# A change to a kernel

A Trainium2 kernel in raw Bass. Each change is traced through the code before it is run; then its result is given, and at the end why.

## The inputs

From the reference program:

~~~python
D_MODEL = 1024
BATCH = 1
SEQ = 1024
DEPTH = 1
CONV_WIDTH = D_MODEL
CONV_K = 3
N_Q_HEADS = 16
N_KV_HEADS = 4
HEAD_DIM = 64
ATTN_WIDTH = N_Q_HEADS * HEAD_DIM
KV_WIDTH = N_KV_HEADS * HEAD_DIM
WINDOW = 128
BLOCK = 128
N_BRANCHES = 2
EPS = 1e-6
NEG_INF = -1e30
IN_SIZES = (CONV_WIDTH, CONV_WIDTH, CONV_WIDTH, CONV_WIDTH,
            ATTN_WIDTH, KV_WIDTH, KV_WIDTH, ATTN_WIDTH,
            N_BRANCHES * D_MODEL)
IN_COLS = sum(IN_SIZES)
SPLIT_POINTS = tuple(int(c) for c in np.cumsum(IN_SIZES)[:-1])
N_MEM = 256
MIX_WIDTH = D_MODEL
POOL_WIDTH = MIX_WIDTH // 2
POOL_GROUPS = 4
POOL_GROUP_DIM = POOL_WIDTH // POOL_GROUPS
POOL_WINDOWS = (2, 4, 8, 16)
GLA_VALUE_WIDTH = MIX_WIDTH - POOL_WIDTH
GLA_KEY_WIDTH = GLA_VALUE_WIDTH // 2
GLA_HEADS = 4
GLA_DK = GLA_KEY_WIDTH // GLA_HEADS
GLA_DV = GLA_VALUE_WIDTH // GLA_HEADS
GLA_GATE_RANK = 16
GLA_GATE_NORMALIZER = 16.0
GLA_CHUNK = 64
OFF_Q = POOL_WIDTH
OFF_K = OFF_Q + GLA_KEY_WIDTH
XATTN_HEADS = 4
def setup_inputs(seed=0):
    out = dict(first_inputs(seed))
    for name, value in second_inputs(seed + 1).items():
        if name != "x":
            out[name + "_2"] = value
    return out
def setup_inputs(seed=0):
    import zlib
    import numpy as np
    out = dict(_drawn_inputs(seed))
    spreads = {}
    factors = {'q_norm_g': 8.0,
     'k_norm_g': 8.0,
     'sinks': 25.643,
     'gate_b': 8.0,
     'gk_b_2': 3.309,
     'gla_norm_w_2': 3.01,
     'norm_xattn_w_2': 8.0,
     'norm_mem_w_2': 7.201,
     'ffn_conv_b_2': 46.766,
     'norm_ffn_w_2': 8.0}
    for name, (base, spread) in spreads.items():
        noise = np.random.default_rng([zlib.crc32(name.encode()), seed]).standard_normal(out[name].shape)
        drawn = base * np.exp(spread * noise) if base else spread * noise
        out[name] = __import__('jax').numpy.asarray(drawn.astype(out[name].dtype))
    for name, factor in factors.items():
        out[name] = (out[name] * factor).astype(out[name].dtype)
    return out
~~~

## The kernel

This version passes the check below. Parts that the changes do not touch are left out, as marked.

~~~python
from contextlib import ExitStack
from itertools import accumulate
import concourse.bass as bass
from concourse import mybir
F32 = mybir.dt.float32
F32R = mybir.dt.float32r
U32 = mybir.dt.uint32
ALU = mybir.AluOpType
ACT = mybir.ActivationFunctionType
AX_X = mybir.AxisListType.X
P = 128
D = 1024
S = 1024
KT = D // P
HALF = 512
# ... lines 16 to 18 left out
V_C, B_C, C_C, Z_C, Q_C, K_C, V_A, Z_A, G_A, G_B = 0, 8, 16, 24, 32, 40, 42, 44, 52, 60
HEADS, KV, DH = 16, 4, 64
MEM = 256
POOL_WINDOWS = (2, 4, 8, 16)
CHUNK = 64
XHEADS, XD = 4, 256
FF = 2816
FF_TILES = FF // P
FF_GROUPS = (8, 8, 6)
Q_TILES = (2, 3, 4, 5, 6, 7, 10, 11)
# ... lines 29 to 36 stand in the diff
UNIT_END = tuple(accumulate(UNIT_STEPS))
def unit_at(step):
    u = next(u for u in range(UNITS) if UNIT_END[u] >= step)
    return u, 2 * (step - UNIT_END[u] + UNIT_STEPS[u]) <= UNIT_STEPS[u]
HALVES_DONE = [unit_at(KT * (m + 1)) for m in range(2 * FILL_IN)]
# ... lines 42 to 48 stand in the diff
T_P = T_WO + 8
T_GL = T_P + 4
T_QK = T_GL + 1
T_V = T_QK + 4
T_R = T_V + 4
T_W2P = T_R + 4
T_WO2 = T_W2P + 8
# ... lines 56 to 103 left out
def hybrid_then_mixer_kernel(nc, x, norm_g, w_in, conv_w, q_norm_g, k_norm_g, sinks, w_conv_out, w_attn_out,
# ... lines 105 to 109 left out
    with ctx:
# ... lines 111 to 117 left out
        A, B, C, DD, E = (base0 + n * BIG for n in range(5))
        WRING = base0 + 5 * BIG
# ... lines 120 to 127 left out
        whi = [at(f"whi{n}", [P, KT, P], F32R, WRING + (2 + n) * wbytes) for n in range(2)]
        wlo = [at(f"wlo{n}", [P, KT, P], F32R, WRING + (4 + n) * wbytes) for n in range(2)]
# ... lines 130 to 166 left out
        TMP = top[0]
# ... lines 168 to 173 left out
        fill = [at(f"filler{n}", [P, S], F32, a) for n, a in enumerate((TMP, TMP + 4 * S, E + 24576, E + 28672))]
# ... lines 175 to 179 left out
        xss, xroot, xinv = (at(name, [P, NB], F32, TMP + 13824 + 32 * n)
                            for n, name in enumerate(("x_square_sums", "x_root", "x_inverse")))
# ... lines 182 to 216 left out
        cbx = [at(f"c_form_term{n}", [P, HALF], F32, a) for n, a in enumerate((TMP + 12352, late - 1536))]
        cu2 = at("conv_u", [P, 2, S + 2], F32, TMP)
        cvb = at("c_form_v", [P, HALF], F32, late - 1536)
        tv = at("conv_result", [P, S], F32, E + 28672)
        zg = at("o_gate", [P, S], F32, TMP + 8224)
# ... lines 222 to 227 left out
        gate = [at(f"gate{n}", [P, S], F32, a) for n, a in enumerate((TMP + 8224, TMP))]
        h1 = at("h1", [P, HALF], F32, TMP + 12352)
        A, B, C, DD, E = C, DD, E, A, B
# ... lines 231 to 262 left out
        rth = [at(f"r_tanh{n}", [P, HALF], F32, at_) for n, at_ in enumerate((TMP + 12 * S, TMP + 8 * S))]
        go = [at(f"go{n}", [P, 4, P], F32, at_)
              for n, at_ in enumerate((TMP + 10 * S, E + 14336, TMP + 8 * S))]
# ... lines 266 to 278 left out
        xroot3, xpos, xneg = (at(name, [P, NB], F32, TMP + 12 * S + 32 * n)
                              for n, name in enumerate(("x3_root", "x3_inverse", "x3_minus_inverse")))
# ... lines 281 to 299 left out
        bx = [at(f"form_term{n}", [P, HALF], F32, a) for n, a in enumerate((TMP + 12352, late - 1536))]
# ... lines 301 to 309 left out
        y = at("y", [P, NB, D], F32, B)
        gfin = at("gfin", [P, D], F32, C)
        ojunk = at("out_squares", [P, NB, P], F32, C + 4 * D)
        HB = NB // 2
        osq = at("out_square_sums", [P, NB, KT], F32, C + 8 * D)
        osum, oroot, oinv = (at(name, [P, NB], F32, C + 8 * D + 1024 + 32 * n)
                             for n, name in enumerate(("out_sum", "out_root", "out_inverse")))
        def by_half(a):
            return a.rearrange("p (m q) n -> p q m n", q=2)
        bank = [ctx.enter_context(nc.psum_tensor(f"bank{n}", [P, 2, HALF], F32)) for n in range(4)]
        def ps(n):
            return bank[n // 2][:, n % 2, :]
        s_par1 = sem("first_params_loaded")
        s_par = sem("params_loaded")
        s_par2 = sem("later_params_loaded")
        s_x = [sem(f"x_loaded{n}") for n in range(4)]
        s_const = sem("consts_built")
        s_w = [sem(f"weights_loaded{n}") for n in range(2)]
        s_whi = sem("weights_hi")
        s_wlo = sem("weights_lo")
        s_acc = sem("acc_ready")
        s_free = sem("acc_free")
# ... lines 332 to 451 left out
        s_c = sem("form_results")
        s_tap0 = sem("ffn_first_tap")
        s_tap = sem("ffn_conv_done")
# ... lines 455 to 463 left out
        V_BANKS = (4, 5, 4, 5)
        SUM_BANKS = (4, 6)
        ring = list(range(15)) + ["r0", 15, "r1"]
        CONSTS, LATE_CONSTS = 16, 35
        def tiles(w):
            return w.rearrange("(k p) (t n) -> p k t n", p=P, n=P)
        w1 = tiles(w_in[0])
# ... lines 471 to 483 stand in the diff
        vo_spill = nc.dram_tensor("mem_v_out_spill", [P, KT * KT * P], F32).ap()\
            .rearrange("p (f k n) -> p f k n", f=KT, k=KT)
        f_spill = nc.dram_tensor("ffn_spill", [P, FF_TILES * S], F32).ap().rearrange("p (t s) -> p t s", t=FF_TILES)
        LASTP = FORM_PAIRS - 1
        C_LAST = C_PAIRS - 1
        C_PAIR = [16 * ((T_YB + 1 - n) // 2 + 1) for n in range(2)]
        W_PAIR = [16 * ((T_DN + 1 - n) // 2 + 1 + C_PAIRS) for n in range(2)]
        BRAW0, BU0, AS0, AHI0, M0, CP0, R0 = 16, 8, 4 * C_PAIRS, 7 * C_PAIRS, 7 * C_PAIRS + 1, 3 * C_PAIRS, 4 * C_PAIRS
# ... lines 492 to 520 left out
        def _(sp):
            def load(t, slot, src):
                if not isinstance(t, int) or t >= 2:
                    sp.wait_ge(s_wlo, t - 1)
                k = src.shape[1]
                sp.dma_start(wraw[slot][:, 0:k, :], src).then_inc(s_w[slot], 16)
            def loads(t0, n, *srcs):
                m = len(srcs)
                with sp.Fori(0, n // m) as i:
                    for j, (w, c, step) in enumerate(srcs):
                        load(m * i + (t0 + j), (t0 + j) % 2, w[:, :, bass.ds(i * step + c, 1), :]
# ... lines 532 to 536 left out
            load(0, 0, w1[:, :, K_C, :])
            load_x(0)
            load_x(1)
            load(1, 1, w1[:, :, K_C + 1, :])
            load_x(2)
            load_x(3)
            for f in range(KT):
                sp.wait_ge(s_xc, f + 5)
                sp.dma_start(spill_v[:, f, :], xt32[:, f, :]).then_inc(s_spill, 16)
            for t in range(2, T_F):
# ... lines 547 to 557 stand in the diff
            load_conv(0, 0)
            sp.wait_ge(s_wlo, T_YB)
            load_conv(0, 1)
            wa, wc = tiles(w_attn_out[0]), tiles(w_conv_out[0])
            for p in range(C_PAIRS):
                sp.wait_ge(s_as, 4 * p + 4)
                sp.wait_ge(s_alo, 7 * p + 3)
                if p < C_LAST:
                    load_conv(p + 1, 0)
                else:
                    load(T_YB, T_YB % 2, wa[:, :, 0, :])
# ... lines 569 to 571 left out
                else:
                    load(T_YB + 1, (T_YB + 1) % 2, wa[:, :, 1, :])
            for n in range(2, 8):
                load(T_YB + n, (T_YB + n) % 2, wa[:, :, n, :])
# ... lines 576 to 585 left out
            load(T_GL, T_GL % 2, w2g[:, :, 0, :])
# ... lines 587 to 592 left out
            for j in range(len(X_TILES) + KT):
                t = T_XQ + j
                if j < len(X_TILES):
# ... lines 596 to 603 left out
                    else:
                        load(t, t % 2, {"q": wq, "k": wkv, "v": wkv[:, :, KT:, :]}[kind][:, :, n, :])
                else:
# ... lines 607 to 609 left out
                    load(t, t % 2, vo_spill[:, f, :, :])
# ... lines 611 to 624 left out
            def next_pair(p, stored=None, last=False):
                sp.wait_ge(s_as, 4 * p + (AS0 + 4))
                sp.wait_ge(s_alo, 7 * p + (AHI0 + 3))
                if last:
                    load(T_DN, T_DN % 2, wd[:, :, 0, :])
# ... lines 630 to 634 left out
                if last:
                    load(T_DN + 1, (T_DN + 1) % 2, wd[:, :, 1, :])
# ... lines 637 to 640 left out
            for n in range(PLAIN):
                load(T_FF + 2 * n, G0, gate_of(n))
                load(T_FF + 2 * n + 1, G1, gate_of(n + FF_TILES))
# ... lines 644 to 656 left out
            for r, done in enumerate((3, 3, 4, 7)):
# ... lines 658 to 664 left out
            load(T_DN + 2, T_DN % 2, wd[:, :, 2, :])
            store_f(FF_TILES - 1)
            load(T_DN + 3, (T_DN + 1) % 2, wd[:, :, 3, :])
# ... lines 668 to 685 left out
        def _(pool):
            built = Tally(pool, s_const)
            built.link(pool.memset(ident[:, :], 0.0))
            built.link(pool.affine_select(out=ident[:, :], in_=ident[:, :], compare_op=ALU.not_equal, fill=1.0,
# ... lines 690 to 699 left out
            built.link(pool.affine_select(out=mask_rest[:, :], in_=mask_rest[:, :], compare_op=ALU.is_gt, fill=NEG,
                                          base=0, pattern=[[1, 2 * P]], channel_multiplier=-1))
            built.link(pool.affine_select(out=mask_rest[:, :], in_=mask_rest[:, :], compare_op=ALU.is_ge, fill=NEG,
# ... lines 703 to 726 left out
            def store_filler(j):
                pool.wait_ge(s_free, 2 * (T_F + j) + 2)
                pool.dma_start(fill_spill[:, j, :], fill[j % 4][:, :]).then_inc(FILLED[j % 4], 16)
# ... lines 730 to 742 left out
            for u in range(UNITS):
                for m in range(1, 2 * FILL_IN, 2):
# ... lines 745 to 749 left out
                    load_x_again(0)
            load_x_again(1)
            store_filler(FILL_IN)
            store_o(NB - 1)
            load_x_again(2)
            for j in range(FILL_IN + 1, FILLERS):
                store_filler(j)
# ... lines 757 to 771 stand in the diff
                    q, f = 64 * (h % 2), 2 * g + h // 2
                    pool.dma_start(o32[q:q + 64, f:KT:4, :], o_parts[g, :, h:KT:4, :]).then_inc(OB, 16)
            for n in range(4):
                pool.wait_ge(FILLED[n], RING)
            for p in range(C_PAIRS + 1):
# ... lines 777 to 786 stand in the diff
            for f in range(KT):
                pool.dma_start(ycraw[:, f, :], conv_spill[:, f, :]).then_inc(s_conv_back[f], 16)
            for n in range(2, 2 * KT):
                load_gate(n)
            built.link(pool.memset(cmask[:, :], 1.0))
            built.link(pool.affine_select(out=cmask[:, :], in_=cmask[:, :], compare_op=ALU.is_ge, fill=0.0,
                                          base=0, pattern=[[1, P]], channel_multiplier=-1))
            built.link(pool.memset(cmask[0:CHUNK, CHUNK:P], 0.0))
# ... lines 795 to 820 left out
            for j, (kind, n) in enumerate(X_TILES):
# ... lines 822 to 829 left out
        def _(pe):
            def each(sem, base):
                return lambda k, h: None if h else (sem, base + k + 1)
            def dense(t, slot, hi, lo, k_tiles=KT, ready=None, free=None):
                pe.wait_ge(s_wlo, t + 1)
                for h in range(2):
                    pe.wait_ge(s_free, 2 * t + (h - 3 if free is None else free[h]))
                    acc = ps(2 * slot + h)
                    for k in range(k_tiles):
                        if ready is not None and ready(k, h) is not None:
                            pe.wait_ge(*ready(k, h))
                        xh, xl = hi[:, k, h * HALF:(h + 1) * HALF], lo[:, k, h * HALF:(h + 1) * HALF]
                        pe.matmul(acc, whi[slot][:, k, :], xh, start=(k == 0), stop=False)
                        pe.matmul(acc, whi[slot][:, k, :], xl, start=False, stop=False)
                        last = pe.matmul(acc, wlo[slot][:, k, :], xh, start=False, stop=(k == k_tiles - 1))
# ... lines 845 to 854 left out
            def ring_bank(user):
# ... lines 856 to 858 left out
                if at_ >= 4:
# ... lines 860 to 862 left out
                    elif before >= KT:
                        pe.wait_ge(s_xc, before - 3)
                    elif before % 2:
# ... lines 866 to 881 left out
            def key_step(t, n):
# ... lines 883 to 885 left out
                xh, xl = (x[:, k, h * HALF:(h + 1) * HALF] for x in (xhi, xlo))
                pe.matmul(ps(2 * t + h), whi[t][:, k, :], xh, start=(k == 0), stop=False)
                pe.matmul(ps(2 * t + h), whi[t][:, k, :], xl, start=False, stop=False)
                last = pe.matmul(ps(2 * t + h), wlo[t][:, k, :], xh, start=False, stop=(k == KT - 1))
# ... lines 890 to 945 left out
            for t in range(3, T_F):
# ... lines 947 to 985 left out
                for kb in range(2):
                    pe.matmul(ps(3), vst[:, b + kb, g, :], pthi[:, kb, :], start=(kb == 0), stop=False)
                    last = pe.matmul(ps(3), vst[:, b + kb, g, :], ptlo[:, kb, :], start=False, stop=(kb == 1))
                last.then_inc(s_o, 1)
            def filler(first, end):
                for step in range(first, end):
                    m, k = step // KT, step % KT
                    t, slot, h = T_F + m // 2, (T_F + m // 2) % 2, m % 2
                    if k == 0:
                        pe.wait_ge(s_wlo, t + 1)
                        pe.wait_ge(s_free, 2 * T_F + m - 2)
                    xh, xl = (x[:, k, h * HALF:(h + 1) * HALF] for x in (xhi, xlo))
                    pe.matmul(ps(m % 3), whi[slot][:, k, :], xh, start=(k == 0), stop=False)
                    pe.matmul(ps(m % 3), whi[slot][:, k, :], xl, start=False, stop=False)
                    last = pe.matmul(ps(m % 3), wlo[slot][:, k, :], xh, start=False, stop=(k == KT - 1))
                    if k == KT - 1:
                        last.then_inc(s_acc, 1)
            for u in range(UNITS):
                if u == 2:
                    pe.wait_ge(s_qvar, 2)
                if u >= 2:
                    turn(u - 2)
                if u >= 3:
                    weigh(u - 3)
                filler(UNIT_END[u] - UNIT_STEPS[u], UNIT_END[u])
# ... lines 1011 to 1019 left out
            filler(FILL_IN * FILL_STEPS, (FILL_IN + 1) * FILL_STEPS)
            turn(UNITS - 1)
            weigh(UNITS - 2)
            filler((FILL_IN + 1) * FILL_STEPS, (FILL_IN + 2) * FILL_STEPS)
            weigh(UNITS - 1)
            filler((FILL_IN + 2) * FILL_STEPS, FILLERS * FILL_STEPS)
            pe.wait_ge(s_sf, UNITS)
            pe.wait_ge(s_od, UNITS)
            for n in range(2 * C_PLAIN):
                t = T_X + n
                dense(t, t % 2, xhi, xlo, free=(-2, -1) if n == 0 else (-2, -1) if n == 1 else None)
            def conv_product(a, b, to, p, q, inc=1):
# ... lines 1032 to 1040 left out
                for k in range(CHK):
                    if p == 0 and b == "t4":
                        pe.wait_ge(s_klo, FORM0 + 12 + k + 1)
                    xh, xl = cform_of(b, k)
                    pe.matmul(o, cahi[a][:, k, :], xh, start=(k == 0 and not onto), stop=False, skip_group_check=True)
                    pe.matmul(o, cahi[a][:, k, :], xl, start=False, stop=False, skip_group_check=True)
                    last = pe.matmul(o, calo[a][:, k, :], xh, start=False, stop=(k == CHK - 1), skip_group_check=True)
                last.then_inc(s_m, inc)
            def conv_step(p, q):
# ... lines 1050 to 1059 left out
                else:
                    if p:
                        pe.wait_ge(s_c, 4 * p - 2)
# ... lines 1063 to 1065 left out
                pe.wait_ge(s_c, 4 * p + 1)
                conv_product("s4", "b22", "z", p, q)
            conv_product("a11", "b11", "x", 0, 0)
            for p in range(C_PAIRS):
                conv_step(p, p % 2)
            for n in range(8):
                if n == 1:
                    pe.wait_ge(s_c, 4 * C_LAST + 2)
# ... lines 1074 to 1088 left out
            for h in range(2):
                pe.wait_ge(s_free, 2 * T_GL + (h - 3))
                for k in range(KT):
                    for n, x in enumerate((x2hi, x2lo)):
                        last = pe.matmul(ps(2 * slot + h)[0:32, :], whi[slot][:, k, 0:32],
# ... lines 1094 to 1122 left out
            def last_r_steps(h, steps):
                t, slot = T_W2P - 1, (T_W2P - 1) % 2
                for k in steps:
                    xh, xl = (x[:, k, h * HALF:(h + 1) * HALF] for x in (x2hi, x2lo))
                    pe.matmul(ps(2 * slot + h), whi[slot][:, k, :], xh, start=(k == 0), stop=False)
                    pe.matmul(ps(2 * slot + h), whi[slot][:, k, :], xl, start=False, stop=False)
                    last = pe.matmul(ps(2 * slot + h), wlo[slot][:, k, :], xh, start=False, stop=(k == KT - 1))
# ... lines 1130 to 1190 left out
            def part(t, h, acc, hi, lo, sem, value, steps=range(4)):
                slot = t % 2
                pe.wait_ge(s_wlo, t + 1)
                for k in steps:
                    pe.wait_ge(sem, value if value else k + 1)
                    xh, xl = hi[:, k, h * HALF:(h + 1) * HALF], lo[:, k, h * HALF:(h + 1) * HALF]
                    pe.matmul(acc, whi[slot][:, k, :], xh, start=(k == 0), stop=False)
                    pe.matmul(acc, whi[slot][:, k, :], xl, start=False, stop=False)
                    last = pe.matmul(acc, wlo[slot][:, k, :], xh, start=False, stop=(k == 3))
# ... lines 1200 to 1249 left out
            def mem_tile(t, slot):
# ... lines 1251 to 1253 left out
                for k in range(KT):
                    pe.matmul(acc, whi[slot][:, k, :], mthi[:, k, :], start=(k == 0), stop=False)
                    pe.matmul(acc, whi[slot][:, k, :], mtlo[:, k, :], start=False, stop=False)
                    last = pe.matmul(acc, wlo[slot][:, k, :], mthi[:, k, :], start=False, stop=(k == KT - 1))
                last.then_inc(s_acc, 2)
            def mem_v_out(t, slot, n):
# ... lines 1260 to 1262 left out
                for a in range(2):
                    pe.wait_ge(s_free, 2 * t + (a - 3))
                    for k in range(2):
                        vh, vl = (w[:, 2 * h + k, a * P:(a + 1) * P] for w in (mvhi, mvlo))
                        wh, wl = (w[slot][:, 4 * k:4 * k + 4, :].rearrange("p b n -> p (b n)") for w in (whi, wlo))
# ... lines 1268 to 1271 left out
            def x_tile(j):
# ... lines 1273 to 1276 left out
                elif kind == "o":
# ... lines 1278 to 1322 left out
            def first_out(h):
# ... lines 1324 to 1326 left out
                for k in range(KT):
                    if k == 6:
                        pe.wait_ge(s_x_pt_lo, 14 + 2 * h)
                    xh, xl = xphi[:, k, h * HALF:(h + 1) * HALF], xplo[:, k, h * HALF:(h + 1) * HALF]
                    pe.matmul(ps(2 * slot + h), whi[slot][:, k, :], xh, start=(k == 0), stop=False)
                    pe.matmul(ps(2 * slot + h), whi[slot][:, k, :], xl, start=False, stop=False)
                    last = pe.matmul(ps(2 * slot + h), wlo[slot][:, k, :], xh, start=False, stop=(k == KT - 1))
# ... lines 1334 to 1354 left out
            def form_product(a, b, to, p, q, inc=1):
# ... lines 1356 to 1361 left out
                for k in range(HK):
                    if first and b == "t4":
                        pe.wait_ge(s_xlo, 36 + k + 1)
                    xh, xl = form_of(b, k)
                    pe.matmul(o, ahi[a][:, k, :], xh, start=(k == 0 and not onto), stop=False, skip_group_check=True)
                    pe.matmul(o, ahi[a][:, k, :], xl, start=False, stop=False, skip_group_check=True)
                    last = pe.matmul(o, alo[a][:, k, :], xh, start=False, stop=(k == HK - 1), skip_group_check=True)
                last.then_inc(s_m, inc)
            def form_step(p, q, first=False, last=False):
# ... lines 1371 to 1379 left out
                else:
                    if not first:
                        pe.wait_ge(s_c, 4 * p + (R0 - 2))
# ... lines 1383 to 1385 left out
                pe.wait_ge(s_c, 4 * p + (R0 + 1))
# ... lines 1387 to 1394 left out
            def down_tile(t, slot, n0):
                pe.wait_ge(s_wlo, t + 1)
                for h in range(2):
                    pe.wait_ge(s_free, 2 * t + (h - 3))
                    for k in range(8):
                        pe.wait_ge(s_ffn_lo, n0 + k + 1)
                        xh, xl = fhi[n0 + k][:, h * HALF:(h + 1) * HALF], flo[n0 + k][:, h * HALF:(h + 1) * HALF]
                        pe.matmul(ps(2 * slot + h), whi[slot][:, k, :], xh, start=(k == 0), stop=False)
                        pe.matmul(ps(2 * slot + h), whi[slot][:, k, :], xl, start=False, stop=False)
                        last = pe.matmul(ps(2 * slot + h), wlo[slot][:, k, :], xh, start=False, stop=(k == 7))
                    last.then_inc(s_acc, 1)
            def first_down_tile():
                slot = T_DN % 2
                pe.wait_ge(s_wlo, T_DN + 1)
                for ks in (range(0, 6), range(6, 8)):
                    for h in range(2):
                        for k in ks:
                            pe.wait_ge(s_ffn_lo, k + 1)
                            xh, xl = fhi[k][:, h * HALF:(h + 1) * HALF], flo[k][:, h * HALF:(h + 1) * HALF]
                            pe.matmul(ps(2 * slot + h), whi[slot][:, k, :], xh, start=(k == 0), stop=False)
                            pe.matmul(ps(2 * slot + h), whi[slot][:, k, :], xl, start=False, stop=False)
                            last = pe.matmul(ps(2 * slot + h), wlo[slot][:, k, :], xh, start=False, stop=(k == 7))
# ... lines 1417 to 1438 left out
            def last_steps(n):
                t, h, slot = T_LAST + n, n // KT, (T_LAST + n) % 2
                for k in range(FF_GROUPS[-1]):
# ... lines 1442 to 1444 left out
                    xh, xl = fhi[m][:, h * HALF:(h + 1) * HALF], flo[m][:, h * HALF:(h + 1) * HALF]
                    pe.matmul(ps(2 * slot + h), whi[slot][:, k, :], xh, start=(k == 0), stop=False)
                    pe.matmul(ps(2 * slot + h), whi[slot][:, k, :], xl, start=False, stop=False)
                    last = pe.matmul(ps(2 * slot + h), wlo[slot][:, k, :], xh, start=False,
# ... lines 1449 to 1458 left out
        def _(act):
            def split(t, slot):
                pairs = (C_PAIRS if t >= T_YB else 0) + (FORM_PAIRS if t >= T_DN else 0)
# ... lines 1462 to 1465 left out
                act.activation(whi[slot][:, 0:n, 0:m], wraw[slot][:, 0:n, 0:m], ACT.Copy).then_inc(s_whi, 1)
            def split_at(i, m, t0):
                slot = t0 % 2
                act.wait_ge(s_w[slot], i * (8 * m) + 16 * (t0 // 2 + 1 + C_PAIRS))
                act.wait_ge(s_acc, i * (2 * m) + 2 * (t0 - 1))
                act.activation(whi[slot][:, :, :], wraw[slot][:, :, :], ACT.Copy).then_inc(s_whi, 1)
# ... lines 1472 to 1568 left out
            for t in range(2, T_F):
# ... lines 1570 to 1572 left out
                if t + 2 <= T_F:
# ... lines 1574 to 1626 left out
            def splits_due(u, early):
                for j, (v, first) in enumerate(SPLITS_DUE):
                    if first == early and v + (not early) == u:
                        split(T_F + j + 2, (T_F + j) % 2)
            for u in range(UNITS):
                if u == 0:
                    split(T_F + 1, (T_F + 1) % 2)
# ... lines 1634 to 1646 left out
            t = T_F + FILL_IN
# ... lines 1648 to 1656 left out
            for n in range(3, FILLERS - FILL_IN + 1):
# ... lines 1658 to 1675 left out
            def c_weight_hi(name, p):
# ... lines 1677 to 1695 left out
                elif name == "a11":
                    act.wait_ge(s_m, 1 if p == 1 else 7 * p - 8)
                elif name in ("a12", "a22", "s4"):
                    act.wait_ge(s_m, 7 * p + {"a12": -3, "a22": 0, "s4": 1}[name])
                act.activation(cahi[name][:, :, :], src, ACT.Copy).then_inc(s_ahi, 1)
            def conv_tap(b):
                act.wait_ge(s_tap, 4 * b + 1)
                if b:
                    act.wait_ge(s_conv_stored, 16 * b)
                else:
                    act.wait_ge(FILLED[3], RING)
                c = PCOL["conv_w"] + b
                act.activation(tv[:, :], cu2[:, 0, 0:S], ACT.Copy, scale=pcol[:, c:c + 1]).then_inc(s_tap0, 1)
            def z_silu(b):
                if b:
                    act.wait_ge(s_c, 8 * b)
                else:
                    act.wait_ge(s_free, 2 * (T_X + 3))
                act.activation(cu2[:, 0, 2:2 + S], cu2[:, 0, 2:2 + S], ACT.Silu).then_inc(s_silu, 1)
            def after(n):
                if n % 2:
                    z_silu(n // 2)
                else:
                    conv_tap(n // 2)
            def o_silu(n):
                act.wait_ge(ZB, 16 * (n + 1))
                act.activation(zg[:, :], zg[:, :], ACT.Silu).then_inc(s_zs, 1)
            def o_hi(n):
                act.activation(ohi[:, n, :], o32[:, n, :], ACT.Copy).then_inc(s_zhi, 1)
            def c_y_begin(p, q):
# ... lines 1726 to 1730 left out
                if p >= 2:
                    act.wait_ge(s_c, 4 * p - 6)
                act.activation(ps(CBANKS[q]["y"]), ps(CBANKS[q]["x"]), ACT.Copy).then_inc(s_cp, 1)
            def c_copy_v(p, q):
                act.wait_ge(s_m, 7 * p + (2 if p == C_LAST else 3))
                if p:
                    act.wait_ge(s_c, 4 * p - 1)
# ... lines 1738 to 1752 stand in the diff
                    act.wait_ge(s_og, KT)
                    o_hi(0)
                    o_hi(1)
                    c_copy_u3(p, q)
                    split(T_YB, T_YB % 2)
                    for n in range(2, KT):
                        o_hi(n)
# ... lines 1760 to 1781 left out
            after(0)
            c_weight_hi("a11", 0)
            c_weight_hi("s1", 0)
            after(1)
            c_weight_hi("a12", 0)
            c_weight_hi("s2", 0)
            c_y_begin(0, 0)
            act.wait_ge(s_acc, 2 * T_YB)
            for k in range(CHK):
                c_form_hi("t4", k, 3)
            c_weight_hi("s3", 0)
            c_copy_v(0, 0)
# ... lines 1794 to 1800 stand in the diff
                act.activation(gate[n % 2][:, :], gate[n % 2][:, :], ACT.Tanh, scale=0.5, bias=hgb[:, c:c + 1])\
                    .then_inc(s_gt, 1)
            for n in range(KT):
                gate_tanh(n)
                split(T_YB + n + 2, (T_YB + n) % 2)
                act.wait_ge(s_conv_back[n], BACK[n] + 16)
                act.activation(ychi[:, n, :], ycraw[:, n, :], ACT.Copy).then_inc(s_chi, 1)
# ... lines 1808 to 2058 left out
            def weight_hi(name, p, free=None):
# ... lines 2060 to 2080 left out
                elif name == "a11":
                    act.wait_ge(s_m, M0 + 1 if isinstance(p, int) and p == 1 else 7 * p + (M0 - 8))
                elif name in ("a12", "a22", "s4"):
# ... lines 2084 to 2111 left out
            def silu(n, conv):
                act.wait_ge(s_tap, 2 * n + (TAP0 + conv))
# ... lines 2114 to 2135 left out
            def y_begin(p, q):
                act.wait_ge(s_m, M0 + 1 if isinstance(p, int) and p == 0 else 7 * p + (M0 - 1))
                if not isinstance(p, int) or p >= 2:
                    act.wait_ge(s_c, 4 * p + (R0 - 6))
                act.activation(ps(FORM_BANKS[q]["y"]), ps(FORM_BANKS[q]["x"]), ACT.Copy).then_inc(s_cp, 1)
            def copy_v(p, q, last=False):
                act.wait_ge(s_m, 7 * p + (M0 + (2 if last else 3)))
                if not isinstance(p, int) or p:
                    act.wait_ge(s_c, 4 * p + (R0 - 1))
                act.activation(vb[:, :], ps(FORM_BANKS[q]["y"]), ACT.Copy).then_inc(s_cp, 1)
            def copy_u3(p, q, last=False):
                act.wait_ge(s_m, 7 * p + (M0 + (4 if last else 5)))
                act.wait_ge(s_tap, 2 * p + (TAP0 + 2 * PLAIN - (0 if isinstance(p, int) and p == 0 else 1)))
# ... lines 2149 to 2154 left out
            def taps_of(p):
                act.wait_ge(s_c, 4 * p + (R0 + 4))
# ... lines 2157 to 2245 left out
        def _(dve):
            order = Tally(dve, s_dve)
            def split(t, slot):
                dve.wait_ge(s_whi, t + 1)
                n = 4 if isinstance(t, int) and T_W2P <= t < T_XQ else KT
                if isinstance(t, int) and t == T_GL:
                    dve.tensor_tensor(whi[slot][:, :, 16:32], wraw[slot][:, :, 0:16],
                                      whi[slot][:, :, 0:16].bitcast(F32), ALU.subtract).then_inc(s_wlo, 1)
                    return
                dve.tensor_tensor(wlo[slot][:, 0:n, :], wraw[slot][:, 0:n, :], whi[slot][:, 0:n, :].bitcast(F32),
                                  ALU.subtract).then_inc(s_wlo, 1)
            def evac(t, h, slot, dst, parts=(0, P), bank_at=None):
                dve.wait_ge(s_acc, 2 * t + (h + 1))
                lo, hi = parts
                acc = ps(2 * slot + h if bank_at is None else bank_at)
                ins = dve.tensor_tensor(dst, acc[lo:hi, :], R[lo:hi, h * HALF:(h + 1) * HALF], ALU.mult)
                return ins
# ... lines 2263 to 2328 left out
            def q_evac(n, h):
                t, i, q, j = Q_TILES[n], n // 4, 64 * (n % 4 // 2), n % 2
                dve.wait_ge(s_qsq, 2 * n + h + 1)
                for s in range(2):
                    ins = evac(t, h, t % 2, q32[q:q + 64, i, 2 * j + s, h * HALF:(h + 1) * HALF], (64 * s, 64 * s + 64))
# ... lines 2334 to 2370 left out
            for t in range(2, T_F):
                for h in range(2):
                    if t in Q_TILES:
                        q_evac(Q_TILES.index(t), h)
                    else:
                        evac(t, h, t % 2, vraw[:, t - V_TILES[0], h * HALF:(h + 1) * HALF]).then_inc(s_free, 1)
                if t + 2 <= T_F:
# ... lines 2378 to 2435 left out
                                             ALU.mult)
                last.then_inc(s_p, 1)
            def turned_lo(u):
                dve.wait_ge(s_pthi, u + 1)
                dve.tensor_tensor(ptlo[:, :, :], bank[3][:, :, :], pthi[:, :, :].bitcast(F32), ALU.subtract)\
                    .then_inc(s_ptlo, 1)
            def filler_out(m):
                j, h = m // 2, m % 2
                if j >= 4 and h == 0:
                    dve.wait_ge(FILLED[j % 4], 16 * (j // 4))
                evac(T_F + j, h, 0, fill[j % 4][:, h * HALF:(h + 1) * HALF], bank_at=m % 3).then_inc(s_free, 1)
            def splits_due(u, early):
                for j, (v, first) in enumerate(SPLITS_DUE):
                    if first == early and v + (not early) == u:
                        split(T_F + j + 2, (T_F + j) % 2)
            def halves_due(u, early):
                for m, due in enumerate(HALVES_DONE):
                    if due == (u, early):
                        filler_out(m)
            dve.wait_ge(s_vt, 4)
            for u in range(UNITS):
                if u == 0:
                    split(T_F + 1, (T_F + 1) % 2)
# ... lines 2459 to 2476 left out
            t = T_F + FILL_IN
# ... lines 2478 to 2487 left out
            for h in range(2):
                filler_out(2 * FILL_IN + h)
            split(t + 2, t % 2)
            sum_o(UNITS - 1)
            for n in range(1, FILLERS - FILL_IN - 1):
                for h in range(2):
                    filler_out(2 * (FILL_IN + n) + h)
# ... lines 2495 to 2503 left out
            def c_forms(k):
# ... lines 2505 to 2507 left out
                if k == 2:
                    dve.wait_ge(FILLED[2], RING)
# ... lines 2510 to 2569 left out
            def conv_evac(n, h):
                t = T_X + n
                evac(t, h, t % 2, cu2[:, n % 2, 2 + h * HALF:2 + (h + 1) * HALF]).then_inc(s_free, 1)
            def pair_ready(n):
                if n < C_PLAIN:
                    dve.wait_ge(s_free, 2 * (T_X + 2 * n) + 4)
                else:
                    dve.wait_ge(s_c, 4 * (n - C_PLAIN) + 4)
            def after_first(n):
                pair_ready(n)
                if n % 2:
                    dve.wait_ge(s_tap, 2 * n)
                    dve.tensor_tensor(tv[:, :], tv[:, :], cu2[:, 1, 2:2 + S], ALU.mult).then_inc(s_tap, 1)
                else:
                    dve.tensor_tensor(cu2[:, 0, 2:2 + S], cu2[:, 0, 2:2 + S], cu2[:, 1, 2:2 + S], ALU.mult)\
                        .then_inc(s_tap, 1)
            def after_second(n):
                b = n // 2
                if n % 2:
                    dve.wait_ge(s_silu, b + 1)
                    dve.wait_ge(s_tap, 2 * n + 1)
                    dve.tensor_tensor(tv[:, :], tv[:, :], cu2[:, 0, 2:2 + S], ALU.mult).then_inc(s_tap, 1)
                    return
                c = PCOL["conv_w"] + b
                dve.wait_ge(s_tap0, b + 1)
                order.link(dve.scalar_tensor_tensor(out=tv[:, :], in0=cu2[:, 0, 1:1 + S], scalar=pcol[:, c + 8:c + 9],
                                                    in1=tv[:, :], op0=ALU.mult, op1=ALU.add))
                dve.scalar_tensor_tensor(out=tv[:, :], in0=cu2[:, 0, 2:2 + S], scalar=pcol[:, c + 16:c + 17],
                                         in1=tv[:, :], op0=ALU.mult, op1=ALU.add).then_inc(s_tap, 1)
            def c12(p, q):
                dve.wait_ge(s_m, 7 * p + 8)
                dve.tensor_tensor(cu2[:, 0, 2 + HALF:2 + S], ps(CBANKS[q]["z"]), cvb[:, :], ALU.add).then_inc(s_c, 1)
            def normed_hi(p):
                dve.wait_ge(s_c, 4 * p + 3)
                u = cu2[:, :, 2 + HALF:2 + S]
                dve.tensor_tensor(u, u, R[:, HALF:S].rearrange("p (a n) -> p a n", a=1).broadcast_to([P, 2, HALF]),
                                  ALU.mult).then_inc(s_c, 1)
            def c22(p, q):
                dve.wait_ge(s_cp, 3 * p + 3)
                u = cu2[:, 1, 2 + HALF:2 + S]
# ... lines 2610 to 2616 stand in the diff
            def o_gate(n):
                if n == 0:
                    dve.wait_ge(OB, 16 * KT)
                dve.wait_ge(s_zs, n + 1)
                dve.tensor_tensor(o32[:, n, :], o32[:, n, :], zg[:, :], ALU.mult).then_inc(s_og, 1)
            def o_lo(n):
                dve.wait_ge(s_zhi, n + 1)
                dve.tensor_tensor(olo[:, n, :], o32[:, n, :], ohi[:, n, :].bitcast(F32), ALU.subtract)\
                    .then_inc(s_zlo, 1)
            def conv_step(p, q):
                n, last = p + C_PLAIN - 1, p == C_LAST
                if p:
                    c12(p - 1, 1 - q)
                    normed_hi(p - 1)
# ... lines 2631 to 2640 stand in the diff
                    c22(p, q)
                    split(T_YB, T_YB % 2)
                    o_lo(2)
                    c11_c21(p, q)
                    for m in range(3, KT):
                        o_lo(m)
                    split(T_YB + 1, (T_YB + 1) % 2)
# ... lines 2648 to 2661 left out
            for h in range(2):
                filler_out(2 * (FILLERS - 1) + h)
            split(T_X + 1, (T_X + 1) % 2)
            c_forms(1)
            for n in range(2):
                dve.wait_ge(FILLED[n], RING)
            order.link(dve.memset(cu2[:, :, 0:2], 0.0))
# ... lines 2669 to 2675 left out
            after_first(0)
            c_forms(3)
            after_second(0)
            dve.wait_ge(s_tap, 2)
# ... lines 2680 to 2689 left out
            c_weight_lo("a12", 0)
            c_weight_sum("s3", 0)
            for k in range(CHK):
                c_form_lo("t4", k, 12 + k + 1)
            c_weight_lo("s3", 0)
            c_weight_lo("a22", 0)
            for p in range(C_PAIRS):
# ... lines 2697 to 2704 stand in the diff
                dve.wait_ge(s_acc, 2 * t + h + 1)
                dve.scalar_tensor_tensor(out=h1[:, :], in0=gate[n % 2][:, h * HALF:(h + 1) * HALF], scalar=1.0,
                                         in1=ps(2 * (t % 2) + h), op0=ALU.add, op1=ALU.mult).then_inc(s_free, 1)
                dve.wait_ge(s_free, 2 * t + h + 1)
                m = merged[:, n % KT, h * HALF:(h + 1) * HALF]
                if n < KT:
                    order.link(dve.tensor_scalar(m, h1[:, :], 0.5, None, ALU.mult))
# ... lines 2712 to 2756 left out
            for g, w in enumerate(POOL_WINDOWS):
                t, slot = T_P + g, (T_P + g) % 2
                for h in range(2):
                    evac(t, h, slot, pool32[:, g, h * HALF:(h + 1) * HALF]).then_inc(s_free, 1)
# ... lines 2761 to 2775 left out
            for h in range(2):
                evac(T_GL, h, T_GL % 2, glow[:, h * HALF:(h + 1) * HALF], (0, 32)).then_inc(s_free, 1)
            split(T_GL + 2, T_GL % 2)
            def put(n, dst):
                for h in range(2):
                    evac(n, h, n % 2, dst[:, h * HALF:(h + 1) * HALF]).then_inc(s_free, 1)
# ... lines 2782 to 2851 left out
            evac(T_W2P - 1, 0, (T_W2P - 1) % 2, r32[:, 3, 0:HALF]).then_inc(s_free, 1)
# ... lines 2853 to 2921 left out
            evac(T_W2P - 1, 1, (T_W2P - 1) % 2, r32[:, 3, HALF:S]).then_inc(s_free, 1)
# ... lines 2923 to 3117 left out
            def taps(n, u, dst, c, m):
# ... lines 3119 to 3122 left out
                dve.scalar_tensor_tensor(out=dst[:, :], in0=u[:, 2:2 + S], scalar=col[2], in1=dst[:, :],
                                         op0=ALU.mult, op1=ALU.add).then_inc(s_tap, 1)
            def product(n):
                dve.wait_ge(s_silu, n + (SILU0 + 1))
                dve.wait_ge(s_tap, 2 * n + (TAP0 + 2))
                dve.tensor_tensor(yv[:, :], yv[:, :], yg[:, :], ALU.mult).then_inc(s_ffn_prod, 1)
            for n in range(PLAIN):
                t = T_FF + 2 * n
                if n:
                    dve.wait_ge(s_tap, 2 * n + (TAP0 - 1))
                for h in range(2):
                    evac(t, h, G0, ug[:, 2 + h * HALF:2 + (h + 1) * HALF]).then_inc(s_free, 1)
# ... lines 3135 to 3143 left out
                if n + 1 == PLAIN:
# ... lines 3145 to 3149 left out
                    dve.wait_ge(s_tap, 2 * n + TAP0)
                    for h in range(2):
                        evac(t + 1, h, G1, uv[:, 2 + h * HALF:2 + (h + 1) * HALF]).then_inc(s_free, 1)
                else:
                    if n:
                        dve.wait_ge(s_tap, 2 * n + TAP0)
                    for h in range(2):
                        evac(t + 1, h, G1, uv[:, 2 + h * HALF:2 + (h + 1) * HALF]).then_inc(s_free, 1)
# ... lines 3158 to 3163 left out
            def c12(p, q):
                dve.wait_ge(s_m, 7 * p + (M0 + 8))
                hi = slice(2 + HALF, 2 + S)
                dve.tensor_tensor(ug[:, hi], ps(FORM_BANKS[q]["z"]), vb[:, :], ALU.add).then_inc(s_c, 1)
            def normed_hi(p):
                dve.wait_ge(s_c, 4 * p + (R0 + 3))
                u = u2[:, :, 2 + HALF:2 + S]
                dve.tensor_tensor(u, u, R[:, HALF:S].rearrange("p (a n) -> p a n", a=1).broadcast_to([P, 2, HALF]),
                                  ALU.mult).then_inc(s_c, 1)
            def c22(p, q):
                dve.wait_ge(s_cp, 3 * p + (CP0 + 3))
                u = uv[:, 2 + HALF:2 + S]
                dve.tensor_tensor(u, ps(FORM_BANKS[q]["z"]), u, ALU.add).then_inc(s_c, 1)
            def c11_c21(p, q):
                dve.wait_ge(s_m, 7 * p + (M0 + 7))
                dve.wait_ge(s_tap, 2 * p + (TAP0 + 2 * PLAIN))
                dve.tensor_tensor(u2[:, :, 2:2 + HALF], bank[FORM_BANKS[q]["x"] // 2][:, :, :],
                                  R[:, 0:HALF].rearrange("p (a n) -> p a n", a=1).broadcast_to([P, 2, HALF]),
                                  ALU.mult).then_inc(s_c, 1)
# ... lines 3183 to 3315 left out
def kernel(**inputs):
# ... lines 3317 to 3322 left out
    for name in _INS:
        a = _np.ascontiguousarray(inputs[name])
        arrays[f"in_{name}_dram"] = a
        args.append(nc.dram_tensor(f"in_{name}_dram", a.shape, _mybir.dt.from_np(a.dtype), kind="ExternalInput").ap())
    for i, (shape, dtype) in enumerate(_OUTS):
        dt = _mybir.dt.from_np(_np.dtype(dtype))
        args.append(nc.dram_tensor(f"out_{i}_dram", shape, dt, kind="ExternalOutput").ap())
# ... lines 3330 to 3332 left out
~~~

## The check

Each version is built for the chip and then run in the instruction-level simulator with its race detector on. The run must end, and the outputs must be finite and agree with the reference within bounds. A version can fail by a data race, a semaphore race, a deadlock, NaN or inf, wrong values, a read of memory that it has not written, or a refusal by the build. The simulator fills memory that was never written with NaN and refuses most reads of bytes that still belong to an earlier tile. The race detector takes semaphore waits and drains, with what follows from them, as order. Queue order serves between TensorE's matmuls and transposes, except in the row-tile case below; on another engine it does not order a compute instruction's write after an earlier compute instruction's read, whatever the distance. It also counts as data races, when nothing orders them, two engines on one PSUM bank and 32-partition quadrant, reads included; two matmuls from different row tiles of one tiling mode into one bank and quadrant; and two Pool instructions in which different Q7 cores both read or both write the same 16 partitions, the cores being counted from each operand's start partition. A wait on an engine's compute instruction covers its earlier compute instructions. Most reads of SBUF or PSUM bytes last written under another tensor's name are refused, padding included.

## Change 1, to the kernel above

~~~diff
--- before.py
+++ after.py
@@ -29,8 +29,10 @@
 SUMS_BEHIND = (4, 4, 5, 6, 8, 9, 11, 12)
 V_TILES = (8, 9)
 T_F = 12
-FILLERS = 24
-FILL_IN = 20
+FILL_TILES = [Z_A + n for n in range(8)] + [G_B + n for n in range(6)] + [G_A + n for n in range(6)]
+EXTRA_PAIRS = ((G_B + 6, G_B + 7), (G_A + 6, G_A + 7))
+FILLERS = len(FILL_TILES)
+FILL_IN = 18
 FILL_STEPS = 2 * KT
 UNITS = 4 * NB
 UNIT_STEPS = tuple((FILL_IN * FILL_STEPS * (u + 1)) // UNITS - (FILL_IN * FILL_STEPS * u) // UNITS for u in range(UNITS))
@@ -42,7 +44,8 @@
 SPLITS_DUE = [unit_at(FILL_STEPS * j) for j in range(1, FILL_IN)]
 T_X = T_F + FILLERS
 C_PLAIN = 2
-C_PAIRS = 2 * KT - C_PLAIN
+CONV_PAIRS = 2 * KT - C_PLAIN
+C_PAIRS = CONV_PAIRS + len(EXTRA_PAIRS)
 T_YB = T_X + 2 * C_PLAIN
 T_YA = T_YB + 8
 T_WO = T_YA + 8
@@ -471,13 +474,15 @@
         spill = nc.dram_tensor("x_spill", [P, KT * S], F32).ap()
         spill_v = spill.rearrange("p (k s) -> p k s", k=KT)
         conv_spill = nc.dram_tensor("conv_spill", [P, KT * S], F32).ap().rearrange("p (k s) -> p k s", k=KT)
-        fill_spill = nc.dram_tensor("filler_spill", [P, FILLERS * S], F32).ap()\
-            .rearrange("p (t s) -> p t s", t=FILLERS)
+        SPILLED = FILLERS + 2 * len(EXTRA_PAIRS)
+        spilled_at = {c: n for n, c in enumerate(FILL_TILES + [c for pair in EXTRA_PAIRS for c in pair])}
+        fill_spill = nc.dram_tensor("filler_spill", [P, SPILLED * S], F32).ap()\
+            .rearrange("p (t s) -> p t s", t=SPILLED)
         o_spill = nc.dram_tensor("o_spill", [D, S], F32).ap()
         o_parts = o_spill.rearrange("(g d n) s -> g d n s", g=2, d=DH)
         FILLED, XR, OB, ZB, OS = s_conv_back[0:4], *s_conv_back[4:8]
         RING = 16 * FILLERS // 4
-        BACK = (RING, RING, RING, RING, 16 * 3, 16 * KT, 16 * KT, 32 * KT)
+        BACK = (RING + 16, RING + 16, RING, RING, 16 * 3, 16 * KT, 16 * KT, 32 * KT)
         GATES, VO0 = s_vo_stored, 16 * KT
         FORM0 = 4
         CBANKS = ({"x": 0, "y": 1, "z": 6}, {"x": 2, "y": 3, "z": 4})
@@ -547,11 +552,14 @@
                 c = Q_C + Q_TILES.index(t) if t in Q_TILES else V_A + t - V_TILES[0]
                 load(t, t % 2, w1[:, :, c, :])
             for j in range(FILLERS):
-                load(T_F + j, (T_F + j) % 2, w1[:, :, (G_B, Z_A, G_A)[j % 3] + j // 3, :])
+                load(T_F + j, (T_F + j) % 2, w1[:, :, FILL_TILES[j], :])
             for n, c in enumerate((V_C, C_C, Z_C, B_C)):
                 load(T_X + n, (T_X + n) % 2, w1[:, :, c, :])
             def load_conv(p, n):
-                c = ((V_C, C_C), (Z_C, B_C))[p % 2][n] + 1 + p // 2
+                if p < CONV_PAIRS:
+                    c = ((V_C, C_C), (Z_C, B_C))[p % 2][n] + 1 + p // 2
+                else:
+                    c = EXTRA_PAIRS[p - CONV_PAIRS][n]
                 slot = C1 if n else C0
                 sp.dma_start(wraw[slot][:, :, :], w1[:, :, c, :]).then_inc(s_w[slot], 16)
             sp.wait_ge(s_wlo, T_YB - 1)
@@ -757,15 +765,19 @@
             def load_z(n):
                 if n:
                     pool.wait_ge(s_og, n)
-                pool.dma_start(zg[:, :], fill_spill[:, 3 * n + 1, :]).then_inc(ZB, 16)
+                pool.dma_start(zg[:, :], fill_spill[:, spilled_at[Z_A + n], :]).then_inc(ZB, 16)
             def store_conv(b):
                 pool.wait_ge(s_tap, 4 * b + 4)
                 pool.dma_start(conv_spill[:, b, :], tv[:, :]).then_inc(s_conv_stored, 16)
             def load_gate(n):
                 if n >= 2:
                     pool.wait_ge(s_free, 2 * (T_YB + n - 2) + 2)
-                i, j = n % KT, 2 if n >= KT else 0
-                pool.dma_start(gate[n % 2][:, :], fill_spill[:, 3 * i + j, :]).then_inc(GATES[n % 2], 16)
+                j = spilled_at[(G_A if n >= KT else G_B) + n % KT]
+                pool.dma_start(gate[n % 2][:, :], fill_spill[:, j, :]).then_inc(GATES[n % 2], 16)
+            def store_extra(e):
+                pool.wait_ge(s_c, 4 * (CONV_PAIRS + e) + 4)
+                pool.dma_start(fill_spill[:, FILLERS + 2 * e:FILLERS + 2 * e + 2, :], cu2[:, :, 2:2 + S])\
+                    .then_inc(FILLED[e], 16)
             pool.wait_ge(s_braw, 16)
             for g in range(2):
                 for h in range(4):
@@ -777,10 +789,14 @@
                 if p == C_PAIRS:
                     pool.wait_ge(s_og, KT)
                     load_gate(0)
-                if p % 2 == 0:
+                if p > CONV_PAIRS:
+                    store_extra(p - CONV_PAIRS - 1)
+                elif p % 2 == 0:
                     store_conv(p // 2)
                 if 2 <= p < 2 + KT:
                     load_z(p - 2)
+            for e in range(len(EXTRA_PAIRS)):
+                pool.wait_ge(FILLED[e], RING + 16)
             load_gate(1)
             pool.wait_ge(s_m, 7 * C_PAIRS + 1)
             pool.wait_ge(s_conv_stored, 16 * KT)
@@ -1738,15 +1754,19 @@
                 act.activation(cvb[:, :], ps(CBANKS[q]["y"]), ACT.Copy).then_inc(s_cp, 1)
             def c_copy_u3(p, q):
                 act.wait_ge(s_m, 7 * p + (4 if p == C_LAST else 5))
-                act.wait_ge(s_tap, 2 * p + 2 * C_PLAIN - 1)
+                if p > CONV_PAIRS:
+                    act.wait_ge(FILLED[p - CONV_PAIRS - 1], RING + 16)
+                else:
+                    act.wait_ge(s_tap, 2 * p + 2 * C_PLAIN - 1)
                 act.activation(cu2[:, 1, 2 + HALF:2 + S], ps(CBANKS[q]["y"]), ACT.Copy).then_inc(s_cp, 1)
             def conv_step(p, q):
                 last = p == C_LAST
                 c_weight_hi("s4", p)
                 if not last:
                     c_weight_hi("a11", p + 1)
+                if 0 < p <= CONV_PAIRS:
+                    after(p + C_PLAIN - 1)
                 if p:
-                    after(p + C_PLAIN - 1)
                     c_copy_v(p, q)
                 if last:
                     act.wait_ge(s_m, 7 * p + 3)
@@ -1794,7 +1814,6 @@
             c_weight_hi("a22", 0)
             for p in range(C_PAIRS):
                 conv_step(p, p % 2)
-            after(2 * KT - 1)
             def gate_tanh(n):
                 act.wait_ge(GATES[n % 2], 16 * (n // 2 + 1))
                 c = n + 8 if n < KT else n - KT
@@ -2610,7 +2629,10 @@
                 dve.tensor_tensor(u, ps(CBANKS[q]["z"]), u, ALU.add).then_inc(s_c, 1)
             def c11_c21(p, q):
                 dve.wait_ge(s_m, 7 * p + 7)
-                dve.wait_ge(s_tap, 2 * p + 2 * C_PLAIN)
+                if p > CONV_PAIRS:
+                    dve.wait_ge(FILLED[p - CONV_PAIRS - 1], RING + 16)
+                else:
+                    dve.wait_ge(s_tap, 2 * p + 2 * C_PLAIN)
                 dve.tensor_tensor(cu2[:, :, 2:2 + HALF], bank[CBANKS[q]["x"] // 2][:, :, :],
                                   R[:, 0:HALF].rearrange("p (a n) -> p a n", a=1).broadcast_to([P, 2, HALF]),
                                   ALU.mult).then_inc(s_c, 1)
@@ -2631,10 +2653,12 @@
                 c_weight_lo("s4", p)
                 if not last:
                     c_weight_lo("a11", p + 1)
-                after_first(n)
+                if p <= CONV_PAIRS:
+                    after_first(n)
                 if not last:
                     c_weight_sum("s1", p + 1)
-                after_second(n)
+                if p <= CONV_PAIRS:
+                    after_second(n)
                 if last:
                     o_lo(0)
                     o_lo(1)
@@ -2697,8 +2721,6 @@
                 conv_step(p, p % 2)
             c12(C_LAST, C_LAST % 2)
             normed_hi(C_LAST)
-            after_first(2 * KT - 1)
-            after_second(2 * KT - 1)
             def merge(n, h):
                 t = T_YB + n
                 dve.wait_ge(s_gt, n + 1)
~~~

### Trace

1. The hunks in diff order.
 - Constants: FILL_TILES and EXTRA_PAIRS are new. FILLERS goes 24 to 20 and FILL_IN 20 to 18, which moves UNIT_STEPS, T_X and the number of filler halves.
 - C_PAIRS goes 14 to 16, with CONV_PAIRS = 14.
 - DRAM: `fill_spill` is indexed through `spilled_at`, and BACK[0] and BACK[1] gain 16.
 - SP: filler columns come from FILL_TILES, and `load_conv` takes extra columns.
 - Pool: `load_z` and `load_gate` use new indices. `store_extra` reads `cu2` and increments FILLED[e]. The loop and the waits before `load_gate(1)` change.
 - ACT: `c_copy_u3` waits on FILLED, `after` is guarded, and the trailing `after(15)` goes.
 - DVE: `c11_c21` waits on FILLED, `after_first` and `after_second` are guarded, and the trailing calls go.

2. Spill indices. FILL_TILES holds Z_A+0..7 at 0..7, G_B+0..5 at 8..13 and G_A+0..5 at 14..19. The extras G_B+6, G_B+7, G_A+6, G_A+7 are 20..23. `store_extra(0)` writes 20:22 and `store_extra(1)` writes 22:24, matching `spilled_at`. All 24 slots are written, and pool waits `FILLED[n], RING` before the first load and RING+16 before `load_gate(1)`. `load_gate(0)` reads slot 8, a plain filler. Closed.

3. FILLED counts. RING = 16*20//4 = 80, and each of four semaphores receives five stores of 16, which is 80. The extras bring FILLED[0] and FILLED[1] to 96 = RING+16. The `ycraw` load then brings them to 112 = BACK+16, and pool has waited for 96 before issuing it. Closed.

4. Extra pairs on `cu2`. Pair p raises s_c to 4p+1 (c22), 4p+2 (c11_c21), 4p+3 (c12) and 4p+4 (normed_hi). `store_extra(0)` waits 4*14+4 = 60, which is pair 14 complete. Pair 15 writes `cu2` through `c_copy_u3` and `c11_c21`, both behind FILLED[0] >= 96; c22 follows `s_cp` and c12 follows c11_c21. Pair 14 waits s_tap 31 and 32. `after_first(15)` and `after_second(15)` run in DVE step 14 and supply exactly 32, with z_silu(7) in ACT step 14 (s_c >= 56). Closed.

5. Could these waits form a cycle? DVE step 15 runs c12(14) and normed_hi(14) first, giving s_c = 60. Pool, past `store_conv(7)` at s_tap 32, stores extra 0, so FILLED[0] reaches 96 and DVE goes on. No cycle in the printed lines. TAP0 and the `o_gate` calls are in lines left out, so nothing is claimed there.

6. Does `load_gate(1)` overwrite `cu2` while it is read? gate[1] is at TMP, as is cu2. Pool waits FILLED[1] >= 96, so the last store has read cu2; that store had waited s_c 64. Closed by `pool.wait_ge(FILLED[e], RING + 16)`.

7. Unit schedule. 18*16/32 = 9 steps per unit, where it was 10. A half ending at step 9u+r has its evacuation due early for r <= 4. PE half m waits for half m-3, so the next user starts at 9u+r+16. That is unit u+1 only for r = 1 (an early one), and u+2 otherwise. The old spacing had the same two kinds. Last half: 8*36 = 288, unit 31, late. Last due split: 16*17 = 272, unit 30, r = 2, early. Closed.

8. The filler tail. PE runs `filler(288, 304)` (halves 36, 37), then `filler(304, 320)` (38, 39), then `filler(320, 320)`, which is empty. DVE runs `filler_out(36)` and `filler_out(37)`, then `split(t + 2, t % 2)`, now tile T_F+20 = T_X, then `sum_o(31)`. `range(1, FILLERS - FILL_IN - 1)` is range(1, 1), empty. Only later come `filler_out(38)` and `filler_out(39)`, then `split(T_X + 1)`. Every half is evacuated once.

9. Banks of the tail. A filler half uses `ps(m % 3)`. Half 37 is bank 1, half 38 is bank 2, half 39 is bank 0. Before, with 48 halves, 45, 46 and 47 were banks 0, 1 and 2. 40 is not a multiple of three, so the mapping at the end rotates. The next user is `dense(T_X, 0, ...)` with `acc = ps(2 * slot + h)`, banks 0 and 1, and `free=(-2, -1)`, which the change leaves alone.

10. Is bank 0 free when `dense(T_X)` begins? s_free stands at 2*T_F + m + 1 after half m is evacuated, and 2*T_X = 2*T_F + 40. For h = 0 PE waits s_free >= 2*T_X - 2 = 2*T_F + 38, which half 37 meets. Bank 0 holds half 39, whose evacuation brings s_free to 2*T_F + 40 = 2*T_X. The wait is two short. In the old version bank 0 was last used by half 45, whose evacuation gave 2*T_F + 46 = 2*T_X - 2, exactly the wait.

11. Does another wait cover it? `pe.wait_ge(s_wlo, T_X + 1)` is met by `split(T_X)`, which DVE now issues before `sum_o(31)` and before halves 38 and 39. `s_sf` and `s_od` are waited for at UNITS, a per-unit count. Their increments are in lines left out, but the last unit's `sum_o` is printed ahead of `filler_out(38)`. PE's matmuls of half 39 are ordered before those of tile T_X by the TensorE queue, but that does not order DVE's read. The only other wait for DVE in T_X's `dense` is on s_free. For h = 1, 2*T_X - 1 proves half 38 and bank 1 was freed by half 37, so bank 1 is sound. Tile T_X+1 waits 2*T_X for bank 2, also sound.

12. The consequence. `evac` of half 39 reads `ps(0)` on DVE, while PE may issue the T_X matmul with `start=(k == 0)` into `ps(0)`, the same bank and the same quadrants. The Trainium skill's PSUM page says TensorE writes and VectorE accesses to one bank and quadrant collide, are not arbitrated by the hardware, and must be guarded by semaphore. Here none is. Half 39 is the second half of G_A+5, so its values could be lost too, but the unordered pair itself is what the race detector reports.

13. Weighing. The extra-pair stores, the semaphore totals and the spill indices hold. The certain fault is the stale `free=(-2, -1)` for T_X after the halves' bank rotation: the first T_X matmuls write bank 0 with nothing ordering them after DVE's read of half 39. It is met before the conv pairs begin. Wrong gate values would be a later symptom of the same fault. The forecast is a data race on a PSUM bank.

Verdict before the run: it fails with a data race (chance of passing: 5 in 100).

### Result

The version failed with a data race.

~~~text
PsumBankConflict: PSUM bank conflict (core 0): DVE READ(bank0) and the earlier PE WRITE(bank0) both use PSUM bank 0, partitions 0-31, and nothing orders them: the earlier instruction is PE instruction #2342 and engine DVE is only synchronized with PE instructions through #2318.
Prior Instruction I-4269 :  PE Matmult out=[dt.float32@bank0_set:[[1024, 128], [1, 512]]] in=[dt.float32r@xhi_92_set+7168:[[8192, 128], [1, 512]], dt.float32r@wlo0_53_set+896:[[1024, 128], [1, 128]]] start_tensor_calc=False stop_tensor_calc=True tile_size=(128, 128) tile_position=(0, 0)  update:S[acc_ready]++1
Current Instruction I-15896 : DVE TensorTensor wait:S[acc_ready]>=64 out=[dt.float32@filler3_91_set+512:[[1024, 128], [1, 512]]] in=[dt.float32@bank0_set:[[1024, 128], [1, 512]], dt.float32@R_55_set+512:[[1024, 128], [1, 512]]] op=AluOpType.mult  update:S[acc_free]++1
~~~

## Trying a fix

Step 10 found it. The DVE line, `acc_ready`>=64 with `filler3` +512 and bank0, is the evacuation of half 39. The PE line, `wlo0` with `xhi` +7168, is T_X, h = 0, k = 7, whose 24 matmuls separate #2318 from #2342.

~~~diff
--- before.py
+++ after.py
@@ -1044,5 +1044,5 @@
             for n in range(2 * C_PLAIN):
                 t = T_X + n
-                dense(t, t % 2, xhi, xlo, free=(-2, -1) if n == 0 else (-2, -1) if n == 1 else None)
+                dense(t, t % 2, xhi, xlo, free=(0, 0) if n == 0 else (-2, -1) if n == 1 else None)
             def conv_product(a, b, to, p, q, inc=1):
                 onto = (a, b) not in (("a11", "b11"), ("s1", "t1"))
~~~

Tile T_X now waits for `s_free` at 2*T_X, the count after half 39's evacuation, before it writes bank 0; bank 1 follows. T_X+1 already waits for that count. DVE reaches `filler_out(39)` without needing a T_X result in the printed lines, so no cycle is expected. The banks, counts and tile parity of the later code stay as they were. The remaining risk is a fault in the extra pairs that this one hid, or in left-out lines. Chance of passing: 83 in 100.

The patched version passed the check.

The run confirms that the first T_X product had to wait for half 39's evacuation; the patched version was not run on a chip. `free=(0, 0)` cures the fault. The second 0 adds nothing, as the first is waited for earlier in PE's order. T_X's matmuls no longer overlap the evacuations of halves 38 and 39. The pass covers the extra pairs and left-out lines under this check only.

## Why change 1 failed

The deciding rule is the bank rule of the Trainium skill's PSUM page, which step 12 cites: the chip does not arbitrate a TensorE write against a VectorE read of one bank and quadrant, so a semaphore must order them. On a chip the two could meet in bank 0 and raise the collision error with wrong data, or T_X's first matmul could overwrite half 39 before it is read. Before the change, the hand-set count of T_X happened to equal the count after bank 0's last evacuation. That equality held these lines, and it went when the number of halves fell from 48 to 40.

The trace in hindsight. The forecast of a data race was right. Steps 9 and 10 decided it: T_X waited for 2*T_X - 2 = 62, where half 39 in bank 0 needs 64.

Step 11 leaned on left-out increments of `s_sf` and `s_od`; the message settles that they give no order. Steps 4 to 6, on the extra pairs, rest on the printed waits, and the patched version's pass, in the simulator, agrees with them.

To carry over. When a change alters how many items rotate through PSUM banks, recompute which bank the last items land in and check that the next user's hand-set free count, or another wait, covers the last reader of that bank.
